# A change to a kernel

A Trainium2 kernel in raw Bass. Each change is traced through the code before it is run; then its result is given, and at the end why.

## The inputs

From the reference program:

~~~python
D_MODEL = 1024
BATCH = 1
SEQ = 128
DEPTH = 2
DEC_BATCH = 1
DEC_SEQ = 512
PAST_LEN = 128
GRID_W = 64
N_MIXERS = 4
DEEPNORM_ALPHA = (2.0 * DEPTH) ** 0.25
DEEPNORM_BETA = (8.0 * DEPTH) ** -0.25
ADA_CHUNKS = 6
NORM_EPS = 1e-5
M_HEADS = 4
M_DK = 128
M_DV = 256
M_CHUNK = 64
M_FGATE_BIAS = 3.0
G_HEADS = 4
G_DK = 128
G_DV = 256
G_GATE_RANK = 16
G_GATE_NORM = 16.0
G_CHUNK = 32
NA_HEADS = 16
NA_HD = 64
NA_ROWS = 8
NA_COLS = 16
NA_BAND = 2 * NA_COLS
NA_NCB = GRID_W // NA_COLS
MLA_HEADS = 16
MLA_Q_LORA = 512
MLA_KV_LORA = 256
MLA_NOPE = 64
MLA_ROPE = 32
MLA_VD = 64
ROPE_BASE = 10000.0
Q_BLOCK = 128
PEER_HEADS = 8
PEER_NKEYS = 128
PEER_EXPERTS = PEER_NKEYS * PEER_NKEYS
PEER_KDIM = 256
PEER_HALF = PEER_KDIM // 2
PEER_TOPK = 16
PEER_TBLOCK = 128
kernel_name = 'hybrid_diffusion_trunk_step'
~~~

The reference program's inputs, by name, type and shape:

~~~text
x_prompt: float32 [1, 128, 1024]
x_sample: float32 [1, 512, 1024]
c: float32 [1, 1024]
c_ctx: float32 [1024]
state_mlstm_C: float32 [1, 2, 4, 128, 256]
state_mlstm_n: float32 [1, 2, 4, 128]
state_mlstm_m: float32 [1, 2, 4]
state_gla_S: float32 [1, 2, 4, 128, 256]
cache_na_k: float32 [1, 128, 16, 64]
cache_na_v: float32 [1, 128, 16, 64]
cache_mla_ckv: float32 [1, 128, 256]
cache_mla_kpe: float32 [1, 128, 32]
ada_w: float32 [2, 1024, 6144]
ada_b: float32 [2, 6144]
ln_mix_g: float32 [2, 1024]
ln_mix_b: float32 [2, 1024]
ln_ffn_g: float32 [2, 1024]
ln_ffn_b: float32 [2, 1024]
mlstm_w_in: float32 [1024, 3088]
mlstm_b_gate: float32 [16]
mlstm_norm_w: float32 [1024]
mlstm_w_out: float32 [1024, 1024]
gla_w_in: float32 [1024, 3104]
gla_w_gate2: float32 [2, 16, 512]
gla_b_gate2: float32 [2, 512]
gla_norm_w: float32 [256]
gla_w_out: float32 [1024, 1024]
na_w_in: float32 [1024, 3072]
na_rpb: float32 [16, 15, 31]
na_w_out: float32 [1024, 1024]
mla_w_in: float32 [1024, 800]
mla_q_norm: float32 [512]
mla_w_qup: float32 [512, 1536]
mla_kv_norm: float32 [256]
mla_w_kvup: float32 [256, 2048]
mla_w_out: float32 [1024, 1024]
peer_w_q: float32 [2, 1024, 2048]
peer_subkeys: float32 [2, 8, 2, 128, 128]
peer_u: float32 [2, 16384, 1024]
peer_v: float32 [2, 16384, 1024]
~~~

## The kernel

This version passes the check below. Parts that the changes do not touch are left out, as marked.

~~~python
from contextlib import ExitStack
import numpy as np
import concourse.bass as bass
from concourse import mybir
F32 = mybir.dt.float32
U32 = mybir.dt.uint32
ALU = mybir.AluOpType
ACT = mybir.ActivationFunctionType
AX = mybir.AxisListType
P = 128
D = 1024
KD = D // P
HALF = 512
SEQ, DEC_SEQ = 128, 512
NT = (SEQ + DEC_SEQ) // P
# ... lines 16 to 19 left out
NH, DK, DV = 4, 128, 256
# ... lines 21 to 24 left out
EH, TOPK, NKEYS = 8, 16, 128
# ... lines 26 to 28 left out
NB, BL = 4, 32
# ... lines 30 to 43 left out
    at, where = 0, {}
# ... lines 45 to 55 left out
    m.mod = sb("mod", [P, 3, 2, D])
# ... lines 57 to 62 left out
    m.H = m.wrk[:, 8192:13312].rearrange("p (t n) -> p t n", t=NT)
# ... lines 64 to 80 left out
    def sem(self, name):
        self.sems.append(self.nc.alloc_semaphore(f"{self.name}_{name}"))
        return self.sems[-1]
# ... lines 84 to 92 left out
def modulation_rows(nc, m, a, layer):
    NGRP = CHUNKS * D // HALF
    w = a["ada_w"][layer].rearrange("(k p) n -> p k n", p=P)
    with Stage(nc, f"mod{layer}") as st:
        w_full = [st.sem("w_full0"), st.sem("w_full1")]
        ps_full, row_done, c_loaded, c_step, stored, stream_in, cleared, bias_in = (
            st.sem(n) for n in ("ps_full", "row_done", "c_loaded", "c_step", "stored", "stream_in", "cleared", "bias_in"))
        rows = m.big[:, 0:NGRP * P]
# ... lines 101 to 105 left out
        blocks = lambda row: row.rearrange("(g b n) -> b g n", b=4, n=P)
# ... lines 107 to 109 left out
        def _(sp):
            sp.dma_start(cv, a["c2"]).then_inc(c_loaded, 16)
            def load(it, first):
                for s in range(2):
                    g = it * 2 + s
                    if not first:
                        sp.wait_ge(ps_full, g - 1)
                    sp.dma_start(m.W[:, s], w[:, :, bass.ds(g * HALF, HALF)]).then_inc(w_full[s], 16)
            load(0, True)
            sp.wait_ge(cleared, 2)
# ... lines 120 to 132 left out
            for b in range(4):
                for c in range(2):
                    sp.dma_start(blocks(a["rows"][layer, c])[b:b + 1], at_block(rows, b, c)).then_inc(stored, 16)
            sp.wait_ge(stored, 16 * 8)
        @block.tensor
        def _(pe):
            pe.wait_ge(c_step, 4)
            def products(it, first):
                for s in range(2):
# ... lines 142 to 149 left out
                    mm.then_inc(ps_full, 1)
# ... lines 151 to 158 left out
        def _(dve):
            dve.memset(cs, 0.0).then_inc(cleared, 1)
            dve.memset(bias, 0.0).then_inc(cleared, 1)
            dve.wait_ge(c_step, 1)
            dve.tensor_scalar(ex, ex, 1.0, None, ALU.add).then_inc(c_step, 1)
# ... lines 164 to 166 left out
            dve.wait_ge(cleared, 2)
            dve.tensor_tensor(cs[:, :, 0:2], pairs(ex), pairs(cv), ALU.mult).then_inc(c_step, 1)
            dve.wait_ge(bias_in, 16 * 8)
            with dve.Fori(0, NGRP // 2) as it:
                for s in range(2):
                    g = it * 2 + s
                    dve.wait_ge(ps_full, g + 1)
                    dve.tensor_tensor(rows[:, bass.ds(g * P, P)], m.ps[:, s, 0:P],
                                      bias[:, bass.ds(g * P, P)], ALU.add).then_inc(row_done, 1)
def project(nc, m, a, layer):
    w_in = a[("mlstm_w_in", "gla_w_in")[layer]]
    G = w_in.shape[1] - NP_
    gate = (ACT.Sigmoid, ACT.Silu)[layer]
    w = w_in.rearrange("(k p) n -> p k n", p=P)
# ... lines 181 to 196 stand in the diff
                        sp.wait_ge(ps_full, (it * 2 + s - 1) * NT)
                    sp.dma_start(m.W[:, s], w[:, :, bass.ds((it * 2 + s) * HALF, HALF)]).then_inc(w_full[s], 16)
            load(0, True)
            sp.dma_start(wg, w[:, :, NP_:NP_ + G]).then_inc(wg_full, 16)
            with sp.Fori(1, NG // 2) as it:
# ... lines 202 to 210 stand in the diff
                                         op1=ALU.mult).then_inc(modulated, 1)
                dve.wait_ge(modulated, t * 2 + 1)
                dve.tensor_tensor(m.y[:], m.y[:], m.mod[:, 0, c, :], ALU.add).then_inc(modulated, 1)
        @block.tensor
        def _(pe):
            def transpose(t):
                pe.wait_ge(modulated, t * 2 + 2)
                if t > 0:
                    pe.wait_ge(copied, t)
# ... lines 220 to 223 left out
            def products(it, first):
                for s in range(2):
                    pe.wait_ge(w_full[s], it * 16 + 16)
                    for t in range(NT):
                        u = s * NT + t
                        if first and s == 0:
                            if t < NT - 1:
                                transpose(t + 1)
                            pe.wait_ge(copied, t + 1)
                        if not first or u >= BANKS:
                            pe.wait_ge(ps_read, it * 2 * NT + u - BANKS + 1)
# ... lines 235 to 237 left out
                        mm.then_inc(ps_full, 1)
# ... lines 239 to 242 left out
            pe.wait_ge(wg_full, 16)
# ... lines 244 to 247 left out
            mm.then_inc(ps_full, 1)
        @block.scalar
        def _(act):
            def read(it, func, copies=()):
                for s in range(2):
                    for t in range(NT):
# ... lines 254 to 256 left out
                        act.wait_ge(ps_full, it * 2 * NT + u + 1)
                        act.activation(m.proj[:, t, bass.ds((it * 2 + s) * HALF, HALF)],
                                       m.ps[:, u % BANKS, :], func).then_inc(ps_read, 1)
            def copy(t):
                act.wait_ge(transposed, t + 1)
                act.copy(m.hT[:, t, :, :].rearrange("p k n -> p (k n)"),
                         m.ps[:, 5:7, :].rearrange("p b n -> p (b n)")).then_inc(copied, 1)
# ... lines 264 to 268 left out
            act.wait_ge(ps_full, NG * NT + 1)
            act.copy(m.gates[:, :, 0:G], m.ps[:, 7, 0:NT * G].rearrange("p (t g) -> p t g", t=NT)).then_inc(ps_read, 1)
def view_constants(m, where):
    for name, (at, width) in where.items():
        setattr(m, name, m.cst[:, at:at + width])
class Order:
    def __init__(self, sem, steps):
        self.sem, self.steps = sem, steps.split()
    def at(self, i, step):
        return i * len(self.steps) + self.steps.index(step) + 1
# ... lines 279 to 284 left out
def mlstm_scan(nc, m, a):
    FW, BW = 0, 1
    base = [m.wrk[:, 0:8192], m.mod[:].rearrange("p a c n -> p (a c n)")]
    at = [0]
# ... lines 289 to 292 left out
    C = part(NH * DV)
    small = [m.scr[:, 0:64], m.scr[:, 64:128]]
    amax, mu, mprev, blm, den, n_st = ([s[:, 4 * j:4 * j + 4] for s in small] for j in range(6))
    bm = [s[:, 24:32] for s in small]
    last = [s[:, 32:40] for s in small]
# ... lines 298 to 303 left out
    G = m.gates[:, :, 0:16].rearrange("p t (d k h) -> p d k t h", d=2, k=2)
    heads = lambda x: x.rearrange("p (h n) -> p h n", h=NH)
    spread = lambda x, n: x.unsqueeze(2).to_broadcast([P, NH, n])
    cumulate, neg, final = [m.le, m.ge], [m.neg_f, m.neg_b], [m.last, m.first]
    bank = lambda d, j: m.ps[:, 4 * d + j, :]
    KSCALE = DK ** -0.5
    with Stage(nc, "mlstm") as st:
        pool_, dve_, act_, pe_ = ([Order(st.sem(f"{e}_done{d}"), s) for d in range(2)] for e, s in (
            ("pool", "qk"),
            ("dve", "diag masked amax mu shifted a_ei b_t m_t a_m last blm a_wk a_dec m_new qs kw S neg_den den r "
                    "h0 h1 h2 h3 C0 C1 C2 C3 n_dec n_new"),
            ("act", "qT kT E exps ST qsT"),
            ("pe", "tq tk rows QK last tS tqs num den dC dn")))
        pre, cleared, stored, state_in, gate_in = (
            st.sem(n) for n in ("pre", "cleared", "stored", "state_in", "gate_in"))
        block = st.block()
        @block.sync
        def _(sp):
            sp.dma_start(bg, a["mlstm_b_gate"].partition_broadcast(P)).then_inc(gate_in, 16)
            with nc.allow_non_contiguous_dma(reason="normaliser rows of 4 bytes"):
                for d in range(2):
                    sp.wait_ge(dve_[d].sem, dve_[d].at(0, "n_new"))
                    sp.dma_start(a["new_C"][0, d].rearrange("h k v -> k h v"), heads(C[d])).then_inc(stored, 16)
                    sp.dma_start(a["new_n"][0, d].rearrange("h k -> k h"), n_st[d]).then_inc(stored, 16)
                    sp.dma_start(a["new_m"][0, d:d + 1], mprev[d][0:1, :]).then_inc(stored, 16)
                sp.wait_ge(stored, 96)
                for d in range(2):
                    sp.dma_start(heads(C[d]), a["state_mlstm_C"][0, d].rearrange("h k v -> k h v")).then_inc(state_in, 16)
                    sp.dma_start(n_st[d], a["state_mlstm_n"][0, d].rearrange("h k -> k h")).then_inc(state_in, 16)
# ... lines 333 to 349 stand in the diff
        def _(act):
            act.wait_ge(pre, 1)
            for d in range(2):
                act.activation(tmp[d].rearrange("p (t h) -> p t h", t=NT), G[:, d, 1], ACT.Abs).then_inc(pre, 1)
            act.wait_ge(pre, 3)
            for d in range(2):
                act.activation(tmp[d], tmp[d], ACT.Exp, scale=-1.0).then_inc(pre, 1)
# ... lines 357 to 359 left out
            def round_(i):
# ... lines 361 to 367 left out
                for d in range(2):
                    act.wait_ge(dve_[d].sem, dve_[d].at(i, "shifted"))
# ... lines 370 to 383 left out
        def _(pe):
# ... lines 385 to 388 left out
            def round_(i):
# ... lines 390 to 414 left out
                for d in range(2):
                    pe.wait_ge(dve_[d].sem, dve_[d].at(i, "S"))
# ... lines 417 to 422 left out
                for d, t in enumerate(tiles):
                    pe.wait_ge(act_[d].sem, act_[d].at(i, "qsT"))
                    for h in range(NH):
# ... lines 426 to 428 left out
                        mm = pe.matmul(out, qsT[d][:, h * P:(h + 1) * P], C[d][:, h * DV:(h + 1) * DV], start=False, stop=True)
# ... lines 430 to 451 left out
        def _(dve):
            dve.wait_ge(gate_in, 16)
            dve.tensor_tensor(m.gates[:, :, 0:16], m.gates[:, :, 0:16], bg.unsqueeze(1).to_broadcast([P, NT, 16]),
                              ALU.add).then_inc(pre, 1)
# ... lines 456 to 468 left out
            dve.wait_ge(cleared, 7)
            def round_(i):
                first = isinstance(i, int)
                tiles = tiles_of(dve, i)
                def own(d, step):
                    dve.wait_ge(dve_[d].sem, dve_[d].at(i, step))
# ... lines 475 to 480 left out
                for d in range(2):
                    dve.wait_ge(pe_[d].sem, pe_[d].at(i, "rows"))
                    dve.tensor_tensor(heads(E[d]), heads(bank(d, 2)), neg[d].unsqueeze(1).to_broadcast([P, NH, P]),
                                      ALU.add).then_inc(dve_[d].sem, 1)
# ... lines 485 to 487 left out
                for d in range(2):
# ... lines 489 to 491 left out
                    dve.tensor_tensor(mu[d], amax[d], mprev[d], ALU.max).then_inc(dve_[d].sem, 1)
                for d, t in enumerate(tiles):
                    own(d, "mu")
                    dve.tensor_tensor(heads(E[d]), heads(E[d]), spread(mu[d], P), ALU.subtract).then_inc(dve_[d].sem, 1)
                    dve.tensor_tensor(args[d][:, 0:4], mprev[d], mu[d], ALU.subtract).then_inc(dve_[d].sem, 1)
                    dve.tensor_copy(bm[d][:, 0:4], b_all[d][:, t, :]).then_inc(dve_[d].sem, 1)
                    dve.tensor_tensor(bm[d][:, 4:8], b_all[d][:, t, :], mu[d], ALU.add).then_inc(dve_[d].sem, 1)
# ... lines 499 to 501 left out
                for d in range(2):
                    dve.wait_ge(pe_[d].sem, pe_[d].at(i, "last"))
                    dve.tensor_copy(last[d], bank(d, 2)[:, 0:8]).then_inc(dve_[d].sem, 1)
                for d in range(2):
                    own(d, "last")
                    dve.tensor_tensor(blm[d], last[d][:, 0:4], last[d][:, 4:8], ALU.subtract).then_inc(dve_[d].sem, 1)
                for d, t in enumerate(tiles):
                    own(d, "blm")
                    dve.tensor_tensor(args[d][:, 8:12], a_all[d][:, t, :], blm[d], ALU.add).then_inc(dve_[d].sem, 1)
                    dve.tensor_tensor(args[d][:, 12:16], mprev[d], blm[d], ALU.add).then_inc(dve_[d].sem, 1)
                for d in range(2):
                    own(d, "a_dec")
                    dve.tensor_copy(mprev[d], last[d][:, 4:8]).then_inc(dve_[d].sem, 1)
# ... lines 515 to 562 left out
    own = lambda step: dve.wait_ge(order.sem, order.at(i, step))
# ... lines 564 to 582 left out
def mixer_output(nc, m, a, layer):
# ... lines 584 to 592 left out
    SLOTS, PER_TILE, WIDTH = 3, 6, 2 * P
    NB4 = WIDTH // 4
    NGRP = CHUNKS * D // WIDTH
# ... lines 596 to 598 left out
    rows, bias = (m.proj[:, SLOTS + n, 0:NGRP * NB4] for n in range(2))
# ... lines 600 to 602 left out
    with Stage(nc, f"out{layer}") as st:
# ... lines 604 to 606 left out
        loaded, transposed, copied, product = (st.sem(n) for n in ("loaded", "transposed", "copied", "product"))
        passed, norm_loaded, w_loaded, next_in = (st.sem(n) for n in ("passed", "norm_loaded", "w_loaded", "next_in"))
        slot_full = [st.sem(f"slot_full{s}") for s in range(SLOTS)]
        cleared, bias_in, row_full, row_done, stored = (
            st.sem(n) for n in ("cleared", "bias_in", "row_full", "row_done", "stored"))
        block = st.block()
        @block.sync
        def _(sp):
# ... lines 615 to 620 left out
            for n in (1, 0):
                for c in range(2):
                    row = a["rows"][layer, c, (3 + n) * D:(4 + n) * D]
                    sp.dma_start(m.mod[:, n, c, :], row.partition_broadcast(P)).then_inc(next_in, 16)
            if more:
# ... lines 626 to 639 left out
                for b in range(4):
                    for c in range(2):
                        sp.dma_start(blocks(a["rows"][layer + 1, c])[b:b + 1], at_block(rows, b, c)).then_inc(stored, 16)
                sp.wait_ge(stored, 16 * 8)
            sp.wait_ge(next_in, 64)
        if more:
            @block.gpsimd
            def _(pool):
                pool.memset(bias, 0.0).then_inc(cleared, 1)
        n_norm = HV // norm_w.shape[0]
        @block.tensor
        def _(pe):
            def tile(t, rows_too):
                first = is_first(t)
                pe.wait_ge(head.sem, head.at(t, "gated"))
                if not first:
                    pe.wait_ge(copied, t)
# ... lines 657 to 661 left out
                pe.wait_ge(copied, t + 1)
# ... lines 663 to 688 left out
        def _(act):
# ... lines 690 to 692 left out
            def evacuate(t):
# ... lines 694 to 696 left out
                act.copy(m.yT[:].rearrange("p k n -> p (k n)"), m.ps[:, 0:2, :].rearrange("p b n -> p (b n)"))\
                    .then_inc(copied, 1)
# ... lines 699 to 706 left out
        def _(dve):
            def head_norm(t):
                own = lambda step: dve.wait_ge(head.sem, head.at(t, step))
# ... lines 710 to 713 left out
                dve.sem_inc(passed, 1)
# ... lines 715 to 719 left out
                dve.scalar_tensor_tensor(out=var, in0=var, scalar=float(layer == 1), in1=mv[:, :, 1], op0=ALU.mult,
                                         op1=ALU.add).then_inc(head.sem, 1)
                own("ms")
                dve.tensor_scalar(var, var, EPS, None, ALU.add).then_inc(head.sem, 1)
# ... lines 724 to 741 left out
            def residual(t, c):
# ... lines 743 to 748 left out
                dve.scalar_tensor_tensor(out=z, in0=m.X[:, t, :], scalar=ALPHA, in1=z, op0=ALU.mult,
                                         op1=ALU.add).then_inc(rest.sem, 1)
                layer_norm(nc, dve, m, rest, rest_act, t, z, m.X[:, t, :], "added", passed)
            def row_groups(t):
                for q in range(0, PER_TILE, 2):
                    g = (t - 1) * PER_TILE + q
                    dve.wait_ge(row_full, g + 2)
                    dve.tensor_tensor(rows[:, bass.ds(g * NB4, 2 * NB4)], m.ps[:, 4 + q // 2, 0:2 * NB4],
                                      bias[:, bass.ds(g * NB4, 2 * NB4)], ALU.add).then_inc(row_done, 1)
# ... lines 758 to 771 left out
def load_rows(sp, m, a, layer, first, which, ln, sem):
    for n in which:
        for c in range(2):
            row = a["rows"][layer, c, (first + n) * D:(first + n + 1) * D]
            sp.dma_start(m.mod[:, n, c, :], row.partition_broadcast(P)).then_inc(sem, 16)
    for n, name in enumerate(("g", "b")):
        sp.dma_start(m.lnw[:, n, :], a[f"ln_{ln}_{name}"][layer].partition_broadcast(P)).then_inc(sem, 16)
def gla_scan(nc, m, a):
    base = [m.wrk[:, 0:8192], m.mod[:].rearrange("p a c n -> p (a c n)")]
    at = [0]
# ... lines 782 to 784 left out
    KB = part(NB * HALF)
    qT, kT, la, bcS, full, ql, kl, A = (part(HALF) for _ in range(8))
    AT = qT
    S = [m.wrk[:, 7168:8192], m.wrk[:, 13312:14336]]
# ... lines 789 to 808 left out
    with Stage(nc, "gla") as st:
# ... lines 810 to 816 left out
        cleared, stored, state_in, loaded = (st.sem(n) for n in ("cleared", "stored", "state_in", "loaded"))
        block = st.block()
        @block.sync
        def _(sp):
            for d in range(2):
                sp.dma_start(w2[d], a["gla_w_gate2"][d]).then_inc(loaded, 16)
                sp.dma_start(bg[d], a["gla_b_gate2"][d].partition_broadcast(P)).then_inc(loaded, 16)
            for d in range(2):
                sp.wait_ge(dve_[d].sem, dve_[d].at(0, "S3"))
                sp.dma_start(a["new_S"][0, d].rearrange("h k v -> k h v"), heads(S[d])).then_inc(stored, 16)
            sp.wait_ge(stored, 32)
            for d in range(2):
# ... lines 829 to 844 stand in the diff
        def _(act):
            def round_(i):
                def after_pe(d, step):
                    act.wait_ge(pe_[d].sem, pe_[d].at(i, step))
                for d in range(2):
                    after_pe(d, "tq")
                    if not is_first(i):
# ... lines 852 to 861 left out
                for d in range(2):
                    act.wait_ge(dve_[d].sem, dve_[d].at(i, "ql"))
                    act.activation(ql[d], ql[d], ACT.Exp).then_inc(act_[d].sem, 1)
                    for j in range(NB):
                        act.wait_ge(dve_[d].sem, dve_[d].at(i, f"kb{j}"))
                        kb = heads(KB[d][:, j * HALF:(j + 1) * HALF])[:, :, keys(d, j)]
# ... lines 868 to 900 left out
        def _(pe):
# ... lines 902 to 910 left out
            def round_(i, last=False):
# ... lines 912 to 972 left out
        def _(dve):
            dve.wait_ge(cleared, 5)
# ... lines 975 to 978 left out
            def gate_inputs(i):
                for d in range(2):
                    dve.wait_ge(gate_pe[d].sem, gate_pe[d].at(i, "gates"))
                    dve.tensor_tensor(x[d], bank(d, 3), bg[d], ALU.add).then_inc(gate_dve[d].sem, 1)
# ... lines 983 to 987 left out
            def round_(i, last=False):
                tiles = tiles_of(dve, i)
                def after_act(d, step):
                    dve.wait_ge(act_[d].sem, act_[d].at(i, step))
                for d in range(2):
# ... lines 993 to 1000 left out
                    for j in range(NB):
                        kb = heads(KB[d][:, j * HALF:(j + 1) * HALF])[:, :, keys(d, j)]
                        src = heads(bcS[d])[:, :, keys(d, j)]
                        if before(d, j) is None:
# ... lines 1005 to 1009 left out
                if not last:
                    gates16(i + 1, tiles_of(dve, i, 1))
                for d, t in enumerate(tiles):
# ... lines 1013 to 1019 left out
                    for j in range(NB):
                        after_act(d, f"kb{j}")
                        kb = heads(KB[d][:, j * HALF:(j + 1) * HALF])[:, :, keys(d, j)]
# ... lines 1023 to 1027 left out
                if not last:
                    gate_inputs(i + 1)
                for d, t in enumerate(tiles):
                    if d == 1 and not last:
# ... lines 1032 to 1035 left out
                    out = m.H[:, t, :]
                    dve.tensor_tensor(out, out, m.ps[:, 4 * d + 2:4 * d + 4, :].rearrange("p b n -> p (b n)"),
                                      ALU.add).then_inc(dve_[d].sem, 1)
                if not is_first(i):
                    dve.wait_ge(state_in, 32)
                for d in range(2):
                    dve.wait_ge(pe_[d].sem, pe_[d].at(i, "dS"))
                    for h in range(NH):
                        state = S[d][:, h * DV:(h + 1) * DV]
                        dve.scalar_tensor_tensor(out=state, in0=state, scalar=decay[d][:, h:h + 1],
                                                 in1=bank(d, h // 2)[:, (h % 2) * DV:(h % 2 + 1) * DV],
                                                 op0=ALU.mult, op1=ALU.add).then_inc(dve_[d].sem, 1)
# ... lines 1048 to 1051 left out
            with dve.Fori(1, NT - 1) as i:
                round_(i)
            round_(NT - 1, last=True)
ROUTE = ("mx0 mx1 ix0 ix1 cut0 cut1 mxb0 mxb1 ixb0 ixb1 idxf0 idxf cand mxc ixc cutc mxd ixd "
         "row col rc hot picked pair expert neg rsum gate")
def peer(nc, m, a, layer):
    RB = TOPK
# ... lines 1059 to 1064 stand in the diff
    def part(n, buf=m.wrk):
        at[0] += n
        return buf[:, at[0] - n:at[0]]
    flat = lambda x: x.rearrange("p a n -> p (a n)")
    wq = [x.rearrange("p (k n) -> p k n", k=KD) for x in (flat(m.lnw[:]), part(2 * KD * P))]
    sk = part(2 * EH * NKEYS).rearrange("p (g n) -> p g n", g=EH)
    xm = [part(D) for _ in range(NT)]
    acc = [part(D) for _ in range(NT)]
    assert at[0] <= m.wrk.shape[1]
    ring = [m.big[:, r * D:(r + 1) * D] for r in range(RB - 4)] + [m.mod[:, n, c, :] for n in range(2) for c in range(2)]
    xT = [m.big[:, (RB - 4 + t) * D:(RB - 3 + t) * D].rearrange("p (k n) -> p k n", k=KD) for t in range(NT - 1)] + [m.yT[:]]
    diag = [x[:, r * P:(r + 1) * P] for x in (m.y, m.diag) for r in range(KD)]
    at[0] = 0
    small = lambda n: part(n, m.qk)
    expert = small(NT * EH * TOPK).bitcast(U32)
    gates = m.route_gate[:]
    stage = [small(TOPK).bitcast(U32) for _ in range(2)]
    qh = [m.qhT[:, 0], m.qhT[:, 1]]
    s, s2 = small(2 * NKEYS), small(2 * NKEYS)
    top = small(2 * TOPK)
    idx = small(2 * TOPK).bitcast(U32)
    idxf = small(2 * TOPK)
    cand, cand2 = small(TOPK * TOPK), m.scr[:, 0:TOPK * TOPK]
    best, pos = small(TOPK), small(TOPK).bitcast(U32)
    rc, rcf, pair = small(2 * TOPK).bitcast(U32), small(2 * TOPK), small(2 * TOPK)
    ge, neg, rsum = small(TOPK), small(1), small(1)
    act_u, tanh, wv, t1 = ([small(TOPK) for _ in range(2)] for _ in range(4))
    assert at[0] <= m.qk.shape[1]
    hot = m.hot[:]
    three = lambda ap: ap.rearrange("p (a b) -> p a b", b=TOPK)
    four = lambda ap: ap.rearrange("p (c a b) -> p c a b", c=2, b=TOPK)
    with Stage(nc, f"peer{layer}") as st:
        route = Order(st.sem("route"), ROUTE)
        route_act = Order(st.sem("route_act"), "qh scores exp")
        route_pe = Order(st.sem("route_pe"), "qh scores")
        prep = Order(st.sem("prep"), "scaled shifted")
        gelu = Order(st.sem("gelu"), "sq cubic arg half weight")
        gelu_act = Order(st.sem("gelu_act"), "tanh")
        fin = Order(st.sem("fin"), "scaled added " + NORM + " done")
# ... lines 1104 to 1112 stand in the diff
        def _(sp):
            def load_heads(n):
                for e in range(2):
                    if not is_first(n):
                        sp.wait_ge(route_pe.sem, route_pe.at(((n - 1) * 2 + e) * NT + NT - 1, "qh"))
                    sp.dma_start(wq[e], w_q[:, :, bass.ds((n * 2 + e) * 2 * P, 2 * P)]).then_inc(w_full[e], 16)
            load_heads(0)
            sp.dma_start(sk, a["subkeysT"][layer]).then_inc(sk_in, 16)
            with sp.Fori(1, TURNS) as n:
                load_heads(n)
            sp.wait_ge(route_pe.sem, route_pe.at((EH - 1) * NT - 1, "qh"))
            load_rows(sp, m, a, layer, 3, (2,), "ffn", rows_in)
            sp.wait_ge(rows_in, 16 * 4)
        @block.tensor
        def _(pe):
            def transpose(t):
                pe.wait_ge(prep.sem, prep.at(t, "shifted"))
                if t >= 2:
                    pe.wait_ge(xT_copied, t - 1)
# ... lines 1132 to 1134 left out
                tr.then_inc(xT_done, 1)
            def head(n, q):
                R, t, b, e = n * TURN + q, q % NT, q % 2, q // NT
                if t == 0:
                    pe.wait_ge(w_full[e % 2], (n + e // 2 + 1) * 16)
                if is_first(n) and q < LEAD:
                    pe.wait_ge(xT_copied, t + 1)
                else:
                    pe.wait_ge(route_act.sem, route_act.at(R - 2, "scores"))
# ... lines 1144 to 1146 left out
                                       start=k == 0, stop=k == KD - 1)
                mm.then_inc(route_pe.sem, 1)
                pe.wait_ge(route_act.sem, route_act.at(R, "qh"))
                if is_first(n) and q == 0:
                    pe.wait_ge(sk_in, 16)
                for p in range(2):
# ... lines 1153 to 1167 stand in the diff
                transpose(q)
                head(0, q)
            for t in range(LEAD, NT):
                transpose(t)
            pe.wait_ge(xT_copied, NT)
            with pe.Fori(0, TURNS - 1) as n:
                for q in range(TURN):
                    head(n, q + LEAD)
                    sum_v(n, q)
# ... lines 1177 to 1183 stand in the diff
                act.wait_ge(xT_done, t + 1)
                b = v_bank(t % 2)
                act.copy(flat(xT[t]), flat(m.ps[:, b:b + 2, :])).then_inc(xT_copied, 1)
            def scores(R, b, first):
                act.wait_ge(route_pe.sem, route_pe.at(R, "qh"))
                act.copy(qh[b], m.ps[:, 2 + b, 0:2 * P]).then_inc(route_act.sem, 1)
                act.wait_ge(route_pe.sem, route_pe.at(R, "scores"))
                if not first:
                    act.wait_ge(route.sem, route.at(R - 1, "cut1"))
                act.copy(s, m.ps[:, 4 + b, 0:2 * NKEYS]).then_inc(route_act.sem, 1)
            def exp(R):
                act.wait_ge(route.sem, route.at(R, "neg"))
                act.activation(ge, best, ACT.Exp, bias=neg, accum_out=rsum).then_inc(route_act.sem, 1)
            def tanh_(G, b):
                act.wait_ge(gelu.sem, gelu.at(G, "arg"))
                act.activation(tanh[b], t1[b], ACT.Tanh, scale=TANH_SCALE).then_inc(gelu_act.sem, 1)
            def diagonal(G, b):
                act.wait_ge(gelu.sem, gelu.at(G, "weight"))
                act.wait_ge(used_v, G * TOPK + RB)
                for r in range(TOPK):
                    act.activation(diag[r], m.ident, ACT.Copy, scale=wv[b][:, r:r + 1]).then_inc(diagonals, 1)
            def group(n, q, routed):
                G, b = n * TURN + q, q % 2
                if routed:
                    scores(G + LEAD, b, False)
                tanh_(G, b)
                diagonal(G, b)
                if routed:
                    exp(G + LEAD)
            for q in range(LEAD):
# ... lines 1214 to 1217 left out
            for t in range(LEAD, NT):
                copy_xT(t)
            exp(LEAD - 1)
            with act.Fori(0, TURNS - 1) as n:
                for q in range(TURN):
                    group(n, q, True)
            for q in range(TURN):
                group(TURNS - 1, q, q + LEAD < TURN)
                if q >= NT:
# ... lines 1227 to 1232 stand in the diff
                    pool.wait_ge(used_v, G * TOPK + 4)
                    pool.wait_ge(route.sem, route.at(G, "expert"))
                    pool.tensor_copy(stage[b], expert[:, bass.ds(G * TOPK, TOPK)]).then_inc(staged, 1)
                    pool.wait_ge(staged, G + 1)
                    pool.sem_inc(gather_passed, 1)
                    for table, used, free in ((u, used_v, RB), (v, used_u, 0)):
                        for r in range(TOPK):
# ... lines 1240 to 1245 stand in the diff
        @block.vector
        def _(dve):
            def prepare(t):
                c = min(t, 1)
                dve.scalar_tensor_tensor(out=xm[t], in0=m.mod[:, 1, c, :], scalar=1.0, in1=m.X[:, t, :], op0=ALU.add,
                                         op1=ALU.mult).then_inc(prep.sem, 1)
                dve.wait_ge(prep.sem, prep.at(t, "scaled"))
                dve.tensor_tensor(xm[t], xm[t], m.mod[:, 0, c, :], ALU.add).then_inc(prep.sem, 1)
            def route_head(R):
                def own(step):
                    dve.wait_ge(route.sem, route.at(R, step))
                half = lambda x, p: x[:, p * TOPK:(p + 1) * TOPK]
                key = lambda x, p: x[:, p * NKEYS:(p + 1) * NKEYS]
                dve.wait_ge(route_act.sem, route_act.at(R, "scores"))
                dve.sem_inc(passed, 1)
                for p in range(2):
                    dve.max(half(top, p)[:, 0:8], key(s, p)).then_inc(route.sem, 1)
                for p in range(2):
                    dve.wait_ge(route.sem, route.at(R, f"mx{p}"))
                    dve.sem_inc(passed, 1)
# ... lines 1266 to 1268 left out
                for p in range(2):
                    dve.wait_ge(route.sem, route.at(R, f"cut{p}"))
                    dve.sem_inc(passed, 1)
                    dve.max(half(top, p)[:, 8:16], key(s2, p)).then_inc(route.sem, 1)
                for p in range(2):
                    dve.wait_ge(route.sem, route.at(R, f"mxb{p}"))
                    dve.sem_inc(passed, 1)
                    dve.max_index(half(idx, p)[:, 8:16], half(top, p)[:, 8:16], key(s2, p)).then_inc(route.sem, 1)
                own("ixb1")
                dve.tensor_scalar(half(idxf, 0), half(idx, 0), float(layer * NKEYS), None, ALU.add).then_inc(route.sem, 1)
                dve.tensor_copy(half(idxf, 1), half(idx, 1)).then_inc(route.sem, 1)
                dve.tensor_tensor(three(cand), half(top, 0).unsqueeze(2).to_broadcast([P, TOPK, TOPK]),
                                  half(top, 1).unsqueeze(1).to_broadcast([P, TOPK, TOPK]), ALU.add).then_inc(route.sem, 1)
                own("cand")
                dve.sem_inc(passed, 1)
                dve.max(best[:, 0:8], cand).then_inc(route.sem, 1)
                own("mxc")
                dve.sem_inc(passed, 1)
# ... lines 1287 to 1289 left out
                dve.sem_inc(passed, 1)
                dve.max(best[:, 8:16], cand2).then_inc(route.sem, 1)
                own("mxd")
                dve.sem_inc(passed, 1)
# ... lines 1294 to 1296 left out
                dve.tensor_scalar(half(rc, 1), pos, TOPK - 1, None, ALU.bitwise_and).then_inc(route.sem, 1)
# ... lines 1298 to 1300 left out
                dve.tensor_tensor(four(hot), three(rcf).unsqueeze(3).to_broadcast([P, 2, TOPK, TOPK]),
                                  m.iota.unsqueeze(1).unsqueeze(1).to_broadcast([P, 2, TOPK, TOPK]), ALU.is_equal)\
                    .then_inc(route.sem, 1)
                own("hot")
                dve.tensor_tensor(four(hot), four(hot), three(idxf).unsqueeze(2).to_broadcast([P, 2, TOPK, TOPK]),
                                  ALU.mult).then_inc(route.sem, 1)
                own("picked")
                dve.tensor_reduce(three(pair), four(hot), AX.X, ALU.add).then_inc(route.sem, 1)
                own("pair")
                dve.scalar_tensor_tensor(out=expert[:, bass.ds(R * TOPK, TOPK)], in0=half(pair, 0), scalar=float(NKEYS),
                                         in1=half(pair, 1), op0=ALU.mult, op1=ALU.add).then_inc(route.sem, 1)
                dve.tensor_scalar(neg, best[:, 0:1], -1.0, None, ALU.mult).then_inc(route.sem, 1)
                dve.wait_ge(route_act.sem, route_act.at(R, "exp"))
                dve.reciprocal(rsum, rsum).then_inc(route.sem, 1)
                own("rsum")
                dve.tensor_scalar(gates[:, bass.ds(R * TOPK, TOPK)], ge, rsum, 0.5, ALU.mult, ALU.mult)\
                    .then_inc(route.sem, 1)
            def dots(G, t, b):
                for r in range(TOPK):
                    dve.wait_ge(landed[r], (G * 2 + 1) * 16)
                    dve.scalar_tensor_tensor(out=ring[r], in0=ring[r], scalar=1.0, in1=xm[t], op0=ALU.mult,
                                             op1=ALU.mult, accum_out=act_u[b][:, r:r + 1]).then_inc(used_u, 1)
            def weights(G, b):
                own = lambda step: dve.wait_ge(gelu.sem, gelu.at(G, step))
                dve.wait_ge(used_u, (G + 1) * TOPK)
                dve.tensor_tensor(t1[b], act_u[b], act_u[b], ALU.mult).then_inc(gelu.sem, 1)
                own("sq")
                dve.tensor_scalar(t1[b], t1[b], 0.044715, 1.0, ALU.mult, ALU.add).then_inc(gelu.sem, 1)
                own("cubic")
                dve.tensor_tensor(t1[b], t1[b], act_u[b], ALU.mult).then_inc(gelu.sem, 1)
                dve.wait_ge(gelu_act.sem, gelu_act.at(G, "tanh"))
                dve.scalar_tensor_tensor(out=wv[b], in0=tanh[b], scalar=1.0, in1=act_u[b], op0=ALU.add, op1=ALU.mult)\
                    .then_inc(gelu.sem, 1)
                own("half")
# ... lines 1335 to 1346 stand in the diff
                own = lambda step: dve.wait_ge(fin.sem, fin.at(t, step))
                z, c = acc[t], min(t, 1)
                dve.wait_ge(summed, NT + (TURNS - 1) * TURN + NT + t + 1)
                if t == 0:
                    dve.wait_ge(rows_in, 16 * 4)
                else:
                    dve.wait_ge(fin.sem, fin.at(t - 1, "done"))
                dve.tensor_tensor(z, z, m.mod[:, 2, c, :], ALU.mult).then_inc(fin.sem, 1)
                own("scaled")
# ... lines 1356 to 1367 stand in the diff
                    group(n, q, True, False)
            for q in range(TURN):
                group(TURNS - 1, q, q + LEAD < TURN, q == TURN - 1)
                if q >= NT:
                    finish(q - NT)
def store_stream(nc, m, a):
# ... lines 1374 to 1381 left out
def trunk(nc, a, const_cols, where):
    a = dict(a, rows=nc.dram_tensor("modulation_rows", (LAYERS, 2, CHUNKS * D), F32).ap())
# ... lines 1384 to 1420 left out
~~~

## The check

Each version is built for the chip and then run in the instruction-level simulator with its race detector on. The run must end, and the outputs must be finite and agree with the reference within bounds. A version can fail by a data race, a semaphore race, a deadlock, NaN or inf, wrong values, a read of memory that it has not written, or a refusal by the build. The simulator fills memory that was never written with NaN and refuses most reads of bytes that still belong to an earlier tile.

## Change 1, to the kernel above

~~~diff
--- before.py
+++ after.py
@@ -181,16 +181,17 @@
     BANKS = 5
     with Stage(nc, f"proj{layer}") as st:
         w_full = [st.sem("w_full0"), st.sem("w_full1")]
-        wg_full, ps_full, ps_read, rows_in, modulated, transposed, copied = (
-            st.sem(n) for n in ("wg_full", "ps_full", "ps_read", "rows_in", "modulated", "transposed", "copied"))
+        rows_in = [st.sem("rows_in_prompt"), st.sem("rows_in_latents")]
+        wg_full, ps_full, ps_read, modulated, transposed, copied = (
+            st.sem(n) for n in ("wg_full", "ps_full", "ps_read", "modulated", "transposed", "copied"))
         wg = m.yT[:].rearrange("p k n -> p (k n)")[:, 0:KD * 32].rearrange("p (k g) -> p k g", k=KD)[:, :, 0:G]
         block = st.block()
         @block.sync
         def _(sp):
-            for n in (1, 0):
-                for c in range(2):
+            for c in range(2):
+                for n in (1, 0):
                     row = a["rows"][layer, c, n * D:(n + 1) * D]
-                    sp.dma_start(m.mod[:, n, c, :], row.partition_broadcast(P)).then_inc(rows_in, 16)
+                    sp.dma_start(m.mod[:, n, c, :], row.partition_broadcast(P)).then_inc(rows_in[c], 16)
             def load(it, first):
                 for s in range(2):
                     if not first:
@@ -202,9 +203,10 @@
                 load(it, False)
         @block.vector
         def _(dve):
-            dve.wait_ge(rows_in, 64)
             for t in range(NT):
                 c = min(t, 1)
+                if t < 2:
+                    dve.wait_ge(rows_in[c], 32)
                 if t > 0:
                     dve.wait_ge(transposed, t)
                 dve.scalar_tensor_tensor(out=m.y[:], in0=m.mod[:, 1, c, :], scalar=1.0, in1=m.X[:, t, :], op0=ALU.add,
@@ -333,17 +335,17 @@
                     sp.dma_start(mprev[d], a["state_mlstm_m"][0, d].partition_broadcast(P)).then_inc(state_in, 16)
         @block.gpsimd
         def _(pool):
-            pool.memset(m.H, 0.0).then_inc(cleared, 1)
-            for d in range(2):
-                pool.memset(C[d], 0.0).then_inc(cleared, 1)
-                pool.memset(n_st[d], 0.0).then_inc(cleared, 1)
-                pool.memset(mprev[d], 0.0).then_inc(cleared, 1)
             def round_(i):
                 for d, t in enumerate(tiles_of(pool, i)):
                     if not isinstance(i, int):
                         pool.wait_ge(pe_[d].sem, pe_[d].at(i - 1, "tk"))
                     pool.tensor_copy(qk[d], m.proj[:, t, 0:2 * HALF]).then_inc(pool_[d].sem, 1)
             round_(0)
+            for d in range(2):
+                pool.memset(mprev[d], 0.0).then_inc(cleared, 1)
+                pool.memset(C[d], 0.0).then_inc(cleared, 1)
+                pool.memset(n_st[d], 0.0).then_inc(cleared, 1)
+            pool.memset(m.H, 0.0).then_inc(cleared, 1)
             with pool.Fori(1, NT) as i:
                 round_(i)
         @block.scalar
@@ -829,16 +831,16 @@
                 sp.dma_start(heads(S[d]), a["state_gla_S"][0, d].rearrange("h k v -> k h v")).then_inc(state_in, 16)
         @block.gpsimd
         def _(pool):
-            for d in range(2):
-                pool.memset(S[d], 0.0).then_inc(cleared, 1)
-                pool.memset(KB[d], 0.0).then_inc(cleared, 1)
-            pool.memset(m.H, 0.0).then_inc(cleared, 1)
             def round_(i):
                 for d, t in enumerate(tiles_of(pool, i)):
                     if not is_first(i):
                         pool.wait_ge(pe_[d].sem, pe_[d].at(i - 1, "tk"))
                     pool.tensor_copy(qk[d], m.proj[:, t, 0:2 * HALF]).then_inc(pool_[d].sem, 1)
             round_(0)
+            for d in range(2):
+                pool.memset(KB[d], 0.0).then_inc(cleared, 1)
+                pool.memset(S[d], 0.0).then_inc(cleared, 1)
+            pool.memset(m.H, 0.0).then_inc(cleared, 1)
             with pool.Fori(1, NT) as i:
                 round_(i)
         @block.scalar
@@ -1059,6 +1061,7 @@
     TURN = 2 * NT
     TURNS = EH // 2
     LEAD = 2
+    LAST_PE = 6
     w_q = a["peer_w_q"][layer].rearrange("(k p) n -> p k n", p=P)
     u, v = (a[name].rearrange("l e n -> (l e) n") for name in ("peer_u", "peer_v"))
     at = [0]
@@ -1104,9 +1107,9 @@
         fin_act = Order(st.sem("fin_act"), "sqrt")
         w_full = [st.sem("w_full0"), st.sem("w_full1")]
         landed = [st.sem(f"landed{r}") for r in range(RB)]
-        rows_in, sk_in, used_u, used_v, diagonals, summed, staged, xT_done, xT_copied, passed, gather_passed = (
+        rows_in, sk_in, used_u, used_v, diagonals, summed, staged, xT_done, xT_copied, passed, gather_passed, own_v = (
             st.sem(n) for n in ("rows_in", "sk_in", "used_u", "used_v", "diagonals", "summed", "staged", "xT_done",
-                                "xT_copied", "passed", "gather_passed"))
+                                "xT_copied", "passed", "gather_passed", "own_v"))
         block = st.block()
         v_bank = lambda b: 6 * b
         @block.sync
@@ -1153,15 +1156,15 @@
                     mm = pe.matmul(m.ps[:, 4 + b, p * P:(p + 1) * P], qh[b][:, p * P:(p + 1) * P],
                                    sk[:, n * 2 + e, p * NKEYS:(p + 1) * NKEYS], start=True, stop=True)
                 mm.then_inc(route_pe.sem, 1)
-            def sum_v(n, q):
+            def sum_v(n, q, rows=TOPK):
                 G, b = n * TURN + q, q % 2
                 pe.wait_ge(summed, G + NT - 1)
-                for r in range(TOPK):
+                for r in range(rows):
                     pe.wait_ge(landed[r], (G * 2 + 2) * 16)
                     pe.wait_ge(diagonals, G * TOPK + r + 1)
                     for h in range(2):
                         mm = pe.matmul(m.ps[:, v_bank(b) + h, :], diag[r], ring[r][:, h * HALF:(h + 1) * HALF],
-                                       start=r == 0, stop=r == TOPK - 1)
+                                       start=r == 0, stop=r == rows - 1)
                     mm.then_inc(used_v, 1)
             pe.sem_inc(used_v, RB)
             for q in range(LEAD):
@@ -1177,7 +1180,7 @@
             for q in range(TURN):
                 if q + LEAD < TURN:
                     head(TURNS - 1, q + LEAD)
-                sum_v(TURNS - 1, q)
+                sum_v(TURNS - 1, q, TOPK if q < TURN - 1 else LAST_PE)
         @block.scalar
         def _(act):
             def copy_xT(t):
@@ -1227,6 +1230,8 @@
                     layer_norm_sqrt(act, m, fin, fin_act, q - NT)
         @block.gpsimd
         def _(pool):
+            for t in range(NT):
+                pool.memset(acc[t], 0.0).then_inc(summed, 1)
             with pool.Fori(0, EH * NT // 2) as i:
                 for b in range(2):
                     G = i * 2 + b
@@ -1240,6 +1245,8 @@
                             if r % 4 == 0:
                                 pool.wait_ge(used, G * TOPK + r + 4 + free - (TOPK if table is u else 0))
                                 pool.sem_inc(gather_passed, 1)
+                            if table is u and r == RB - 4:
+                                pool.wait_ge(prep.sem, prep.at(NT - 1, "shifted"))
                             pool.indirect_dma_start(ring[r], None, table,
                                                     bass.IndirectOffsetOnAxis(ap=stage[b][:, r:r + 1], axis=0))\
                                 .then_inc(landed[r], 16)
@@ -1335,12 +1342,23 @@
                 dve.tensor_tensor(wv[b], wv[b], gates[:, bass.ds(G * TOPK, TOPK)], ALU.mult).then_inc(gelu.sem, 1)
             def group(n, q, routed, last):
                 G, t, b = n * TURN + q, q % NT, q % 2
+                own = lambda step: dve.wait_ge(gelu.sem, gelu.at(G, step))
                 weights(G, b)
                 if routed:
                     route_head(G + LEAD)
-                if not last:
+                if last:
+                    own("weight")
+                    dve.wait_ge(summed, G + 1)
+                    for n, r in enumerate(range(LAST_PE, TOPK)):
+                        dve.wait_ge(landed[r], (G * 2 + 2) * 16)
+                        if n > 0:
+                            dve.wait_ge(own_v, n)
+                        dve.scalar_tensor_tensor(out=acc[t], in0=ring[r], scalar=wv[b][:, r:r + 1], in1=acc[t],
+                                                 op0=ALU.mult, op1=ALU.add).then_inc(own_v, 1)
+                    dve.wait_ge(own_v, TOPK - LAST_PE)
+                else:
                     dots(G + 1, (q + 1) % NT, 1 - b)
-                dve.wait_ge(used_v, (G + 1) * TOPK + RB)
+                dve.wait_ge(used_v, G * TOPK + (LAST_PE if last else TOPK) + RB)
                 dve.wait_ge(summed, G + 1)
                 dve.tensor_tensor(acc[t], acc[t], flat(m.ps[:, v_bank(b):v_bank(b) + 2, :]), ALU.add).then_inc(summed, 1)
             def finish(t):
@@ -1356,12 +1374,12 @@
                 dve.scalar_tensor_tensor(out=z, in0=m.X[:, t, :], scalar=ALPHA, in1=z, op0=ALU.mult,
                                          op1=ALU.add).then_inc(fin.sem, 1)
                 layer_norm(nc, dve, m, fin, fin_act, t, z, m.X[:, t, :], "added", passed)
-            for t in range(NT):
+            prepare(0)
+            prepare(1)
+            route_head(0)
+            for t in range(LEAD, NT):
                 prepare(t)
-            for t in range(NT):
-                dve.memset(acc[t], 0.0).then_inc(summed, 1)
-            for R in range(LEAD):
-                route_head(R)
+            route_head(1)
             dots(0, 0, 0)
             with dve.Fori(0, TURNS - 1) as n:
                 for q in range(TURN):
~~~

### Trace

1. The diff by hunk.
 - `project`: `rows_in` becomes two semaphores, the `m.mod` row loads run c-major, and vector waits for 32 of `rows_in[c]` at t = 0 and 1.
 - `mlstm_scan`: pool's `round_(0)` moves ahead of the seven `cleared` memsets, which are reordered (`mprev`, `C`, `n_st`, `m.H`).
 - `gla_scan`: the same move with five memsets (`KB`, `S`, `m.H`).
 - `peer` constants and semaphores: `LAST_PE = 6`, new `own_v`.
 - `peer` tensor: `sum_v` takes `rows`; the last group sums only 6 rows.
 - `peer` gpsimd: memsets of `acc[t]` increment `summed`; a `prep` wait comes before u-gather r = 12.
 - `peer` vector: the last group adds rows 6..15 itself into `acc[t]`; prepares and `route_head` are interleaved; the `acc` memsets are removed.

2. `project`. For c = 0 two DMAs (n = 1, then 0) add 32 to `rows_in[0]`; for c = 1 two add 32 to `rows_in[1]`. Vector at t = 0 reads `m.mod[:, 1, 0]` and later `m.mod[:, 0, 0]`, both behind the full 32 of `rows_in[0]`. At t = 1 it waits for 32 of `rows_in[1]`; t = 2..4 keep c = 1, already passed on the same queue. The Trainium skill's DMA page says only the full increment shows that data has landed, and that two DMAs in flight on one semaphore can fill each other's count; here the wait asks for their sum. 32 is that sum, so partial counts cannot pass. The t loop is Python, so `if t < 2` resolves at build time.

3. `mlstm_scan`. Previously the qk increment came after all memsets on pool; does any consumer lean on that? Increments on `cleared`: 2 × 3 + 1 = 7. Vector has `dve.wait_ge(cleared, 7)` before `round_`, so every vector touch of `mprev`, `n_st`, `C` and `m.H` in a round is behind all seven. PE reads `C[d]` in `num` after `act_[d].at(i, "qsT")`. The step list has vector's `qs` before it, and vector reaches `qs` only after the 7. Sync stores and reloads state after `n_new`. The memsets wait for nothing, so vector cannot block them. `qk[d]` is written from `m.proj`, and `m.H` is `m.wrk[:, 8192:13312]`, outside the two bases (`wrk[:, 0:8192]` and `m.mod`). Exactly where `qk` sits is left out, as are lines 357-359 and 385-388, which might use `cleared`. The printed reads are covered.

4. `gla_scan`. The five increments match `dve.wait_ge(cleared, 5)`, which opens the vector block. `KB` is exponentiated by scalar only after `dve_[d].at(i, f"kb{j}")`; `S` is updated by vector, and sync stores it after `S3`. `S` occupies `wrk` 7168:8192 and 13312:14336, and `H` lies between, so the reordered memsets do not overlap. PE's own reads are in omitted lines; their operands `ql` and `KB` come through vector steps behind the wait.

5. `peer` start: can the new order lock? Vector runs prepare 0, prepare 1, `route_head(0)`, prepare 2..4, `route_head(1)`. `route_head(0)` waits for `scores` of R = 0, then for `exp` of R = 0. PE runs transpose 0, head(0,0), transpose 1, head(0,1), transposes 2..4. The scalar loop body (1214-1217) is not printed. The counting of `route_act` ("qh scores exp") requires exp(0) to precede scores(1), because qh of R = 1 must be count 4. At most `copy_xT(1)` then stands before exp(0), and it needs only prepare 1, already issued. scores(1) waits for `cut1` of R = 0, inside `route_head(0)`. `copy_xT(2..4)` wait for prepares issued after `route_head(0)`, and exp(1) follows those copies while `route_head(1)` follows the prepares. PE transpose 2 waits for `xT_copied` 1, transpose 4 for 3, both supplied. No cycle.

6. Pool gathers against `m.mod`. `ring[12..15]` are `m.mod[:, n, c, :]` for n in 0, 1, read by the `prepare`s. Pool can now pass `route.at(0, "expert")` before prepare 2..4 run. At u, r = 12 it waits for `prep.at(4, "shifted")` = 4·2 + 2 = 10, the last prep increment, before issuing. r = 13..15 and the v table follow on pool's queue. `ring[0..11]` are `m.big` columns below 12·D, while xT starts at 12·D. Rewriting them early touches nothing that prepare reads. Vector's prepares do not wait for pool, so this wait ends.

7. `summed` now has two incrementers: pool adds 5, vector one per group. Is there a count that can be met wrongly? G = 0: vector waits for 1, which only a pool memset of `acc[0]` can supply. G = 1: it waits for 2, which one memset plus vector's G = 0 add would also meet. But that add waits for `used_v` 32, hence PE rows from `landed`, hence gathers that pool issued after `pool.wait_ge(staged, 1)`. `staged` comes from a pool copy behind all five memsets.

8. The caution about Q7 cores needs testing here: the Trainium skill's GPSIMD page says a core starts N+1 without waiting for the other cores' N. An instruction completes only when all eight cores are done, and each core takes instructions in order. So the copy's completion means every core finished its memsets. All 5 increments are therefore ordered before vector's first. PE's G = 0 wait for 4 is met by memsets only; G = 1 waits for 5; G = 2 waits for 6, the first add, as bank reuse needs. `acc[t]` at G = 5 waits for 6, the G = 0 add.

9. Last group, G = 39, q = 9, t = 4, b = 1. PE: `rows` = 6, start at r = 0, stop at r = 5, `used_v` reaches 16 + 624 + 6 = 646. Vector waits for 39·16 + 6 + 16 = 646, equal. Other `used_v` waits for G = 39: pool 628 and up to 640 at r = 12, scalar `diagonal` 640. After G = 38 the count is 16 + 39·16 = 640, so all are met without the ten missing increments. Scalar still writes 16 diagonals; PE uses six, and no later group needs the rest.

10. Vector's rows. `own("weight")` closes the write of `wv[1]` before its use as a pointer scalar, the same-engine hazard that the VectorE page measures. `summed` wait 40: 5 memsets plus adds for G = 0..34, so the G = 34 add to `acc[4]` is done. finish(0..3) touches only `acc[0..3]`. Each r in 6..15 waits for `landed[r]` = 80·16 = 1280, the v gather of G = 39. Is the u row still being written there by `dots`? Pool issues v behind `used_u`, and `weights` waited for 640. The index `n` runs 0..9: waits for `own_v` 1..9 chain the read-modify-writes, then 10 closes the last one. Rebinding `n` is harmless, since G is already a value and the `dots` branch is not taken.

11. Legality and values. `ring[r]` and `acc[t]` are full-partition SBUF fp32, both starting at partition 0, so the two-input quadrant hang does not arise; `wv[b][:, r:r+1]` is [P, 1]. Ten scaled rows plus the PSUM sum of six make the same sixteen-term sum. finish(4) waits for 5 + 30 + 5 + 4 + 1 = 45 = 5 memsets + 40 adds. Scalar also reads `wv[1]`, but these two reads of SBUF do not conflict.

12. Weighing. No printed line yields a short count, an overlap or a cycle. The riskiest new access is vector's add into `acc[1]` at G = 1, where the count 2 could mix two engines' increments; `pool.wait_ge(staged, G + 1)`, ahead of the gathers that the G = 0 add depends on, closes it. Remaining doubt rests on a detector that might treat pool and vector increments more strictly, and on omitted lines around `cleared`. The forecast is a pass.

Verdict before the run: it passes the check (chance of passing: 84 in 100).

### Result

The version passed the check.

## Why change 1 passed

A near version failed with a semaphore race:

~~~text
SemaphoreRace: DVE (I-382) waits for semaphore $105 proj0_rows_in >= 32, which can be met by SP (I-343) (incremented it to 16), SP (I-344) (incremented it to 32) and also by SP (I-345) (incremented it to 48), SP (I-346) (incremented it to 64): on hardware the wait may pass after either.
~~~

From that version to this one:

~~~diff
--- before.py
+++ after.py
@@ -182,6 +182,7 @@
     with Stage(nc, f"proj{layer}") as st:
         w_full = [st.sem("w_full0"), st.sem("w_full1")]
-        wg_full, ps_full, ps_read, rows_in, modulated, transposed, copied = (
-            st.sem(n) for n in ("wg_full", "ps_full", "ps_read", "rows_in", "modulated", "transposed", "copied"))
+        rows_in = [st.sem("rows_in_prompt"), st.sem("rows_in_latents")]
+        wg_full, ps_full, ps_read, modulated, transposed, copied = (
+            st.sem(n) for n in ("wg_full", "ps_full", "ps_read", "modulated", "transposed", "copied"))
         wg = m.yT[:].rearrange("p k n -> p (k n)")[:, 0:KD * 32].rearrange("p (k g) -> p k g", k=KD)[:, :, 0:G]
         block = st.block()
@@ -191,5 +192,5 @@
                 for n in (1, 0):
                     row = a["rows"][layer, c, n * D:(n + 1) * D]
-                    sp.dma_start(m.mod[:, n, c, :], row.partition_broadcast(P)).then_inc(rows_in, 16)
+                    sp.dma_start(m.mod[:, n, c, :], row.partition_broadcast(P)).then_inc(rows_in[c], 16)
             def load(it, first):
                 for s in range(2):
@@ -206,5 +207,5 @@
                 c = min(t, 1)
                 if t < 2:
-                    dve.wait_ge(rows_in, 32 * (t + 1))
+                    dve.wait_ge(rows_in[c], 32)
                 if t > 0:
                     dve.wait_ge(transposed, t)
~~~

The easiest place to break is `project`, where vector now starts tile 0 before all four row loads have landed. The wait must prove that the two c = 0 rows are in `m.mod`.

The near version kept one `rows_in` and waited for `32 * (t + 1)`. The message names four SP DMAs that bring it to 16, 32, 48 and 64, and says that DVE's wait for 32 can be met by others than the first two. Issuing c = 0 first gives no completion order: the Trainium skill's DMA page says that completion is not FIFO per issuing engine, and that DMAs sharing a semaphore can fill each other's count. So 32 could stand while a c = 0 row was still partly stale.

Here `.then_inc(rows_in[c], 16)` gives each semaphore two DMAs, and `dve.wait_ge(rows_in[c], 32)` asks for their full sum. No other increment can meet it. The later tiles keep c = 1, already waited for on the same queue.

`summed`, now raised by pool and vector, holds for another reason. Vector's first add waits for `used_v`, which needs landed rows. Those gathers follow `pool.wait_ge(staged, G + 1)`, which stands behind the five memsets. Likewise `pool.wait_ge(prep.sem, prep.at(NT - 1, "shifted"))` holds gathers off `m.mod`. No run without these two waits is shown.

The trace in hindsight. The forecast was right. Step 2 decided it: "32 is that sum, so partial counts cannot pass" is exactly what the near version lacked. Steps 6 to 8 close the other two main risks, with the counts 10 for `prep` and 5 for the memsets. The last group's numbers recount: 646 for `used_v`, 1280 for `landed`, 40 and 45 for `summed`.

Steps 3 and 4 rested partly on left-out PE and scalar lines, and step 5 on scalar's unprinted start loop. The pass settles, for the simulator, the doubt about mixed increments of `summed` and the omitted lines around `cleared`; it settles nothing about the chip.

To carry over. When one wait on several DMAs is split so that work can start earlier, check that each wait asks for the full sum of every DMA raising its semaphore that is ordered neither after the wait nor after the DMAs it counts. A partial count of DMAs in flight together on a shared semaphore does not tell which transfers have landed, whatever order they were issued in.
